# A change to a kernel

A Trainium2 kernel in raw Bass. Each change is traced through the code before it is run; then its result is given, and at the end why.

## The inputs

From the reference program:

~~~python
D_MODEL = 1024
BATCH = 1
SEQ = 512
DEPTH = 2
DEC_BATCH = 8
DEC_SEQ = 1
PAST_LEN = 4096
PAGE_SIZE = 128
N_HEADS = 8
N_KV = 2
HPG = N_HEADS // N_KV
HEAD_DIM = 64
CMP_BLOCK = 32
CMP_STRIDE = 16
CMP_HIDDEN = 64
SEL_BLOCK = 64
N_SEL = 16
WINDOW = 512
QBLOCK = 64
D_A = D_MODEL // 4
CONV_A = 3
D_C = D_MODEL // 4
CONV_C = 31
N_BUCKETS = 32
MAX_DIST = 128
N_MEM = 256
X_HEADS = 4
X_HEAD_DIM = 128
D_FF = -(-8 * D_MODEL // (3 * 256)) * 256
Q_W = N_HEADS * HEAD_DIM
KV_W = 6 * N_KV * HEAD_DIM
NG_W = 3 * N_HEADS
A_W = 3 * D_A
C_W = 2 * D_C
MG_W = 3 * D_MODEL
P_IN = Q_W + KV_W + NG_W + A_W + C_W + MG_W
SPLITS = (Q_W, Q_W + KV_W, Q_W + KV_W + NG_W, Q_W + KV_W + NG_W + A_W, Q_W + KV_W + NG_W + A_W + C_W)
NEG_INF = -1e30
SEL_FORCE = 1e6
SEL_NEG = -1e9
RMS_EPS = 1e-6
LN_EPS = 1e-5
kernel_name = 'hybrid_nsa_shortconv_conformer_decoder_step'
~~~

The reference program's inputs, by name, type and shape:

~~~text
x_prompt: float32 [1, 512, 1024]
x_sample: float32 [8, 1, 1024]
mem_prompt: float32 [1, 256, 1024]
cache_kv: float32 [2, 320, 128, 4, 2, 64]
page_table: int32 [8, 32]
cache_win: float32 [2, 8, 512, 2, 2, 64]
state_conv_a: float32 [2, 8, 2, 256]
state_conv_c: float32 [2, 8, 30, 256]
cache_mem: float32 [2, 8, 256, 2, 4, 128]
rel_bias: float32 [32, 8]
norm_g: float32 [2, 6, 1024]
mem_norm_g: float32 [2, 1024]
w_in: float32 [2, 1024, 5656]
conv_a_w: float32 [2, 3, 256]
conv_c_w: float32 [2, 31, 256]
conv_c_b: float32 [2, 256]
conv_c_ln_g: float32 [2, 256]
conv_c_ln_b: float32 [2, 256]
cmp_w1: float32 [2, 2, 2048, 64]
cmp_b1: float32 [2, 2, 64]
cmp_w2: float32 [2, 2, 64, 64]
cmp_b2: float32 [2, 2, 64]
cmp_pe: float32 [2, 2, 32, 64]
w_nsa_out: float32 [2, 512, 1024]
w_a_out: float32 [2, 256, 1024]
w_c_out: float32 [2, 256, 1024]
w_o: float32 [2, 1024, 1024]
w_xq: float32 [2, 1024, 512]
w_xkv: float32 [2, 1024, 1024]
w_xo: float32 [2, 512, 1024]
w_ffn_in: float32 [2, 1024, 5632]
w_ffn_out: float32 [2, 2816, 1024]
~~~

## The kernel

This version passes the check below. Parts that the changes do not touch are left out, as marked.

~~~python
from contextlib import ExitStack, contextmanager
import numpy as np
import concourse.bass as bass
from concourse import mybir
F32 = mybir.dt.float32
F32R = mybir.dt.float32r
I32 = mybir.dt.int32
U32 = mybir.dt.uint32
ALU = mybir.AluOpType
ACT = mybir.ActivationFunctionType
AX = mybir.AxisListType
P = 128
D_MODEL = 1024
KC = D_MODEL // P
SEQ = 512
NB = 8
TOK = SEQ + NB
HALF = TOK // 2
# ... lines 19 to 23 left out
N_HEADS, N_KV, HD = 8, 2, 64
HPG = N_HEADS // N_KV
# ... lines 26 to 43 left out
U_MIX, U_MG, U_OUT, U_WO, U_XKV, U_XQ, U_XO, U_FI, U_FO, U_END = 0, 20, 44, 52, 60, 68, 72, 80, 124, 148
RING = 4
SLOTS = 4
GATES = U_OUT - U_MG
EARLY = 16
# ... lines 49 to 60 left out
def shape_constants():
# ... lines 62 to 67 left out
    rows = np.concatenate([
# ... lines 69 to 90 left out
def build(nc, A, O):
# ... lines 92 to 94 left out
    def sem(name):
        s = owner[-1].enter_context(nc.semaphore(name))
        sems.append(s)
        return s
# ... lines 99 to 107 left out
                def _(e):
                    e.dma_reset()
                    for s in sems[first:]:
                        e.sem_clear(s)
# ... lines 112 to 118 left out
    with stack:
        xT = sb(stack, "xT", [P, KC, TOK])
        act_hi_at = (nc.sbuf_base + 31) // 32 * 32
        act_hi = sb(stack, "act_hi", [P, KC, TOK], F32R)
        act_lo_at = (nc.sbuf_base + 31) // 32 * 32
        act_lo = sb(stack, "act_lo", [P, KC, TOK], F32R)
        act_f = nc.alloc_sbuf_tensor_at("act_f", [P, KC, TOK], F32, offset=act_hi_at)
        room = nc.alloc_sbuf_tensor_at("room", [P, KC, TOK], F32, offset=act_lo_at)
        w_raw = sb(stack, "w_raw", [P, RING, KC * P])
        w_hi_at = (nc.sbuf_base + 31) // 32 * 32
        w_hi = sb(stack, "w_hi", [P, 2, KC * P], F32R)
        w_lo = sb(stack, "w_lo", [P, 2, KC * P], F32R)
        ident = sb(stack, "ident", [P, P])
# ... lines 132 to 143 left out
        pg = stack.enter_context(nc.psum_tensor("pg", [P, 2, 2, 512], F32))
        pn = stack.enter_context(nc.psum_tensor("pn", [P, 2, 512], F32))
        pa = [stack.enter_context(nc.psum_tensor(f"pa{i}", [P, 512], F32)) for i in range(2)]
# ... lines 147 to 151 left out
        raw_full = [sem(f"raw_full{i}") for i in range(RING)]
        whi_ready, w_ready = sem("whi_ready"), sem("w_ready")
# ... lines 154 to 162 left out
        def unit_parts(v):
# ... lines 164 to 177 left out
            if u < U_WO:
                col = slice(P * (u - U_OUT), P * (u - U_OUT) + P)
# ... lines 180 to 199 left out
        def copies(v):
            u = v % U_END
            return 2 if u < 4 else 4 if U_OUT <= u < U_WO else 1
        def landed(v):
            return 16 * sum(copies(x) for x in range(v % RING, v + 1, RING))
        def tile_of(v):
            L, u = divmod(v, U_END)
            assert not U_MG <= u < U_OUT
            u = u if u < U_FO else U_FO + (u - U_FO) // 3
# ... lines 209 to 215 stand in the diff
            for v in range(lo, min(hi, V_ALL)):
                if v >= RING:
                    if is_split(v - RING):
                        e.wait_ge(w_ready, split_at[v - RING] + 1)
                    else:
                        e.wait_ge(unit_done, v - RING + 1)
                for dst, src in unit_parts(v):
                    e.dma_start(dst, src).then_inc(raw_full[v % RING], 16)
        def split_hi(e, v):
            if v >= V_ALL or not is_split(v):
                return
            n = split_at[v]
            e.wait_ge(raw_full[v % RING], landed(v))
            if n >= 2:
                e.wait_ge(unit_done, SPLIT[n - 2] + 1)
            dst, src = w_hi[:, n % 2, :], w_raw[:, v % RING, :]
            (e.copy(dst, src) if e is nc.scalar else e.tensor_copy(dst, src)).then_inc(whi_ready, 1)
        def split_lo(e, v):
            if v >= V_ALL or not is_split(v):
                return
            n = split_at[v]
            e.wait_ge(whi_ready, n + 1)
            e.tensor_tensor(w_lo[:, n % 2, :], w_raw[:, v % RING, :], w_hi[:, n % 2, :].bitcast(F32), ALU.subtract).then_inc(w_ready, 1)
        def whole(e, v):
            e.wait_ge(raw_full[v % RING], landed(v))
# ... lines 241 to 248 left out
        def unit_pe(e, v, operand, k0=0, kn=KC, first=True, last=True, widths=(HALF, HALF), chunk=None):
            if is_split(v):
                s = split_at[v]
                e.wait_ge(w_ready, s + 1)
# ... lines 253 to 271 left out
        class Norm:
# ... lines 273 to 278 left out
            def gain(self, c):
                at = V_GAIN + KC * self.k + c
                return vecs_all[:, self.L, at:at + 1]
            def square_of(self, c):
                return self.sq[:, 0 if c == 0 else 1 + (c - 1) % (SLOTS - 1), :]
            def act_square(self, e, c, src):
# ... lines 285 to 289 left out
                dst = self.square_of(c)
                e.activation(halves(dst) if len(src.shape) == 3 else dst, src, ACT.Square).then_inc(sq_ready, 1)
# ... lines 292 to 318 left out
            def dve_scaled(self, e, c, src):
# ... lines 320 to 324 left out
                e.scalar_tensor_tensor(self.t[:, n % SLOTS, :], src, self.gain(c), self.bc, ALU.mult, ALU.mult).then_inc(t_ready, 1)
            def end_post(self, e, c):
                n = KC * self.i + c
                e.wait_ge(t_ready, n + 1)
                e.tensor_tensor(xT[:, c, :], xT[:, c, :], self.t[:, n % SLOTS, :], ALU.add).then_inc(ended[n % 2], 1)
# ... lines 330 to 332 left out
            def act_high(self, e, c):
                e.activation(act_hi[:, c, :], xT[:, c, :], ACT.Copy, scale=self.gain(c)).then_inc(hi_ready, 1)
            def dve_low(self, e, c):
                e.wait_ge(hi_ready, KC * self.i + c + 1)
                e.scalar_tensor_tensor(act_lo[:, c, :], xT[:, c, :], self.gain(c), act_hi[:, c, :].bitcast(F32), ALU.mult, ALU.subtract).then_inc(lo_ready, 1)
# ... lines 338 to 376 left out
        def convert_hi(e, n, dst, src, scale=1.0):
            e.activation(dst, src, ACT.Copy, scale=scale).then_inc(op_hi, 1)
        def convert_lo(e, n, dst, src, high, scale=1.0):
            e.wait_ge(op_hi, n + 1)
            e.scalar_tensor_tensor(dst, src, scale, high.bitcast(F32), ALU.mult, ALU.subtract).then_inc(op_lo, 1)
        def mix_stage(block, L, S):
# ... lines 383 to 387 left out
            w1l, w2l, w2z, ng_l, ng_h, ng_r, ng_mm, ng_th, ng_sc = S["mix_sems"]
# ... lines 389 to 409 left out
            def _(e):
                if L == 0:
                    for c in range(1, KC - 1):
                        N.pool_acc(e, c)
                    N.pool_rstd(e)
                else:
                    e.wait_ge(unit_done, v0)
                e.memset(w2[:], 0.0).then_inc(w2z, 1)
            @block.scalar
            def _(e):
                if L == 0:
                    split_hi(e, 0)
                    split_hi(e, 1)
                    for c in range(KC):
                        N.act_high(e, c)
                        N.act_square(e, c, xT[:, c, :])
                for u in range(1, U_MG):
                    split_hi(e, v0 + u + 1)
                e.wait_ge(ng_l, 16)
                e.copy(ng_hi[:], ng_raw[:]).then_inc(ng_h, 1)
                e.wait_ge(ng_sc, 1)
                e.activation(th[:], th[:], ACT.Tanh, scale=0.5).then_inc(ng_th, 1)
# ... lines 432 to 456 left out
            def _(e):
                for u in range(U_MG):
                    unit_pe(e, v0 + u, (act_hi, act_lo), chunk=N.low_chunk if u == 0 else late_tail(N) if u == 1 else None)
                    if u == 1:
                        N.pe_spread(e)
                e.wait_ge(ng_r, 1)
                for k in range(KC):
                    wk = slice(k * P, (k + 1) * P)
                    for n, (w, x) in enumerate(((ng_lo, act_hi), (ng_hi, act_lo), (ng_hi, act_hi))):
                        for h in range(2):
                            mm = e.matmul(pa[h][:, 0:HALF], w[:, wk], x[:, k, h * HALF:(h + 1) * HALF],
                                          start=k == 0 and n == 0, stop=k == KC - 1 and n == 2)
                mm.then_inc(ng_mm, 1)
# ... lines 470 to 480 left out
        def layer_buffers(L):
            S = {"b4": ExitStack(), "b3": ExitStack(), "b2": ExitStack(), "mix_sems": mix_sems[L],
# ... lines 483 to 498 left out
        with phase_semaphores(), ExitStack() as scope:
# ... lines 500 to 524 left out
            with nc.Block() as block:
                @block.sync
                def _(e):
# ... lines 528 to 530 left out
                    for dst, src in ((ident[:], C["ident"]), (rows_oh[:], C["rows"]), (line1h[:], C["line"]), (grp[:], C["grp"]),
                                     (ov[:], C["ov"]), (iota[:], C["iota"]), (jrow[:], C["jrow"]), (flip[:], C["flip"])):
                        e.dma_start(dst, src.ap()).then_inc(ld, 16)
# ... lines 534 to 560 left out
                def _(e):
                    e.memset(minus_half[:], -0.5).then_inc(fill, 1)
                    e.wait_ge(fill, 1)
                    e.wait_ge(m_sqs, 3)
                    e.tensor_tensor(m_rstd[:], m_ms[:], minus_half[:, 0:2], ALU.pow).then_inc(m_pow, 1)
                @block.scalar
                def _(e):
                    e.wait_ge(ldx, 48)
                    for t in range(2):
                        if t:
                            e.wait_ge(m_sqs, 1)
                        e.activation(m_sq[:], m_nat[:, t, :], ACT.Square, accum_out=m_ms[:, t:t + 1]).then_inc(m_sqs, 1)
                @block.vector
                def _(e):
# ... lines 575 to 598 left out
                    for t in range(5):
                        w = P if t < 4 else NB
                        for q in range(2):
                            e.wait_ge(tr_done, n + 1)
                            src = pa[n % 2][:].rearrange("p (c w) -> p c w", c=4)[:, :, 0:w]
                            e.tensor_copy(xT[:, 4 * q:4 * q + 4, P * t:P * t + w], src).then_inc(tr_used, 1)
# ... lines 605 to 650 left out
        S = layer_buffers(0)
        with nc.Block() as block:
            mix_stage(block, 0, S)
        for L in range(DEPTH):
          with phase_semaphores():
            S["cm_in"] = sem("cm_in")
            S["ffn_sems"] = sem("th_f"), sem("hf"), sem("lo_f"), sem("t1_f"), sem("t2_f")
            pem, cbs = sem("pem"), sem("cbs")
            vecs = vecs_all[:, L]
# ... lines 660 to 666 stand in the diff
            gate_n = sb(upto_b2, f"gate_n{L}", [P, QT, NG_W])
            with ExitStack() as scope:
# ... lines 669 to 677 left out
                with nc.Block() as block:
                    @block.sync
                    def _(e):
# ... lines 681 to 690 left out
                        e.dma_start(o_layer("kv_prompt").rearrange("o i (t p) k g d -> p (o i t) (k g d)", p=P), nat[:, 0:4, 0:512]).then_inc(outs, 16)
                        e.dma_start(o_layer("win_prompt").rearrange("o i (t p) k g d -> p (o i t) (k g d)", p=P), nat[:, 0:4, 512:768]).then_inc(outs, 16)
                        e.dma_start(o_layer("kv_sample").rearrange("o b i k g d -> (o b i) (k g d)"), nat[0:NB, 4, 0:512]).then_inc(outs, 16)
                        e.dma_start(o_layer("win_sample")[:, :, WINDOW - 1:WINDOW].rearrange("o b w k g d -> (o b w) (k g d)"), nat[0:NB, 4, 512:768]).then_inc(outs, 16)
# ... lines 695 to 733 left out
                    def _(e):
                        e.activation(th[:], z[:, Z_C + 2:Z_C + 4, :], ACT.Tanh, scale=0.5).then_inc(tanh_c, 1)
                        n = 0
                        for t in range(5):
                            w = P if t < 4 else NB
                            for q in range(2):
                                e.wait_ge(nt_done, n + 1)
                                mm = e.copy(nat[0:w, t, 512 * q:512 + 256 * q], pa[n % 2][0:w, 0:512 - 256 * q])
                                if q == 1 and t < 4:
                                    mm = e.copy(gate_n[:, t, :], pa[n % 2][:, 256:256 + NG_W])
                                mm.then_inc(nt_used, 1)
# ... lines 745 to 752 stand in the diff
                            mm = e.copy(cb[:, i:i + 1], src)
                        mm.then_inc(cbs, 1)
                    @block.vector
                    def _(e):
# ... lines 757 to 759 left out
                        e.tensor_tensor(u_a[:, :, CA - 1:], z[:, Z_A + 4:Z_A + 6, :], z[:, Z_A:Z_A + 2, :], ALU.mult).then_inc(ua_ready, 1)
                        e.wait_ge(tanh_c, 1)
                        e.scalar_tensor_tensor(u_c[:, :, CC - 1:], th[:], 1.0, z[:, Z_C:Z_C + 2, :], ALU.add, ALU.mult).then_inc(uc_ready, 1)
# ... lines 763 to 802 left out
            NCH = SEQ // STRIDE
            with phase_semaphores(), ExitStack() as outer:
              with ExitStack() as scope:
                ck = sb(outer, "ck", [P, NCH])
                cv = sb(outer, "cv", [NCH, P])
# ... lines 808 to 815 left out
                N0 = S["norm0"]
                def side_by_side(e, kv):
                    for q in range(2):
                        for g in range(2):
# ... lines 820 to 825 stand in the diff
                        for tt in range(5):
                            w, at_ = (P, tt * P) if tt < 4 else (NB, SEQ)
                            cut = ident[:] if tt < 4 else ident[:, P - NB:P]
                            mm = e.matmul(N0.bc[:, at_:at_ + w], N0.r[:, tt:tt + 1].broadcast_to([P, P]), cut, start=True, stop=True)
                        mm.then_inc(rn_bc, 1)
                        e.wait_ge(pr_used, 8)
                        for kv in range(2):
                            for i in range(8):
                                mm = e.matmul(pg[:, 0, 0, kv * 64:(kv + 1) * 64], w1[:, kv, i, :], pairs[:, i, 2 * kv:2 * kv + 2, :],
                                              start=i == 0, stop=i == 7)
                        mm.then_inc(comp, 1)
                        e.wait_ge(hid, 1)
                        e.matmul(pa[0][:, 0:NCH], w2[:, 0, :], pairs[:, 0, 0, :], start=True, stop=True)
                        e.matmul(pa[1][0:NCH, 0:P], pairs[:, 0, 1, :], w2[:, 1, :], start=True, stop=True).then_inc(cmp2, 1)
# ... lines 840 to 845 stand in the diff
                            e.copy(second[g * 64:(g + 1) * 64, :, 0:NCH], src[64:128, :, g, :]).then_inc(half2, 1)
                        e.wait_ge(pre, 1)
                        e.activation(thp[:], first[:, :, 0:NCH], ACT.Tanh, scale=0.5).then_inc(thd, 1)
                        e.wait_ge(cmp2, 1)
                        e.activation(ck[:], pa[0][:, 0:NCH], ACT.Identity, bias=vecs[:, V_B2:V_B2 + 1]).then_inc(ck_ready, 1)
                    @block.vector
                    def _(e):
                        link = lambda i: dve_chain(e, i)
                        link(e.memset(second[:], 0.0))
# ... lines 855 to 860 stand in the diff
                            link(e.tensor_copy(first[g * 64:(g + 1) * 64, :, 0:NCH], src[0:64, :, g, :]))
                        e.wait_ge(half2, 2)
# ... lines 863 to 868 left out
                        e.tensor_tensor(cv[:], pa[1][0:NCH, 0:P], b2row[0:NCH, :], ALU.add).then_inc(cv_ready, 1)
              with ExitStack() as scope:
                toep_h = sb(scope, "toep_h", [P, 2, SEQ])
                s_lg = sb(scope, "s_lg", [P, 2, 2, SEQ])
# ... lines 873 to 877 left out
                pT = sb(scope, "pT", [P, 2, 2, SEQ])
                pTc = sb(scope, "pTc", [NCH, 2, P])
                toep_l = [sem("toep_l0"), sem("toep_l1")]
                logit, lg_read, expd, ptr, ptr_used, pv, o_read = (sem(n) for n in (
                    "logit", "lg_read", "expd", "ptr", "ptr_used", "pv", "o_read"))
                probs, ptc_used, gate_half, gate_read, gate_ev = (sem(n) for n in ("probs", "ptc_used", "gate_half", "gate_read", "gate_ev"))
                NG, GSLOT, EACH = EARLY, 4, 2
                g_out = [sem(f"g_out{i}") for i in range(GSLOT)]
                STEPS = 2 * QT
                NSTEP = STEPS * HPG
                vg = L * U_END + U_MG
                def step(n):
                    i, k = divmod(n, STEPS)
                    g, t = divmod(k, QT)
                    return i, g, t, n % 2, slice(g * HD, (g + 1) * HD), (t + 1) * P, 7 + 8 * t
                def quanta(n):
                    return range(min(EACH * (n + 1), 4 * NG), min(EACH * (n + 2), 4 * NG))
                def finished(n):
                    first = 0 if n == 0 else EACH * n + 1
                    last = 4 * NG if n == NSTEP - 1 else min(EACH * (n + 1) + 1, 4 * NG)
                    return range(first, last)
                def gate_slot(u):
                    return z[:, Z_A + u % GSLOT, :]
                with nc.Block() as block:
                    @block.sync
# ... lines 903 to 908 stand in the diff
                                u, part = divmod(j, 4)
# ... lines 910 to 916 stand in the diff
                        for slot in range(GSLOT):
                            e.wait_ge(g_out[slot], 16 * (NG // GSLOT))
                        e.wait_ge(outs, 16 * 11)
                    @block.tensor
                    def _(e):
                        def score(n):
                            i, g, t, s, r, w, nc_ = step(n)
                            if n:
                                e.wait_ge(lg_read, n)
                                if n >= 2:
# ... lines 927 to 933 stand in the diff
                            e.wait_ge(probs, n + 1)
                            if n:
                                e.wait_ge(ptr_used, 2 * n)
                                e.wait_ge(ptc_used, n)
                            for b in range(2):
                                for kt in range(t + 1):
                                    e.transpose(pn[:, b, kt * P:(kt + 1) * P], s_lg[:, s, b, kt * P:(kt + 1) * P], ident[:])
                            e.transpose(pa[1][0:nc_, 0:P], s_cm[:, s, 0:nc_], ident[:]).then_inc(ptr, 1)
                        def values(n):
                            i, g, t, s, r, w, nc_ = step(n)
                            if n + 1 < NSTEP:
                                e.wait_ge(lg_read, n + 2)
# ... lines 946 to 970 stand in the diff
                                mm.then_inc(unit_done, 1)
                        e.wait_ge(ck_ready, 1)
# ... lines 973 to 976 left out
                        for n in range(NSTEP):
# ... lines 978 to 980 left out
                            for at_, j in enumerate(quanta(n)):
                                if at_ == 1:
# ... lines 983 to 987 left out
                    def _(e):
                        link = lambda x: dve_chain(e, x)
                        def read(n):
                            i, g, t, s, r, w, nc_ = step(n)
# ... lines 992 to 1001 left out
                        def normalise(n):
                            i, g, t, s, r, w, nc_ = step(n)
# ... lines 1004 to 1006 left out
                            head = i + g * HPG
# ... lines 1008 to 1011 left out
                            e.tensor_scalar(s_cm[:, s, 0:nc_], s_cm[:, s, 0:nc_], cf[:, 0:1], None, ALU.mult)
                            e.tensor_scalar(s_lg[:, s, 1, 0:w], s_lg[:, s, 1, 0:w], cf[:, 2:3], None, ALU.mult).then_inc(probs, 1)
                        def copy(n):
                            i, g, t, s, r, w, nc_ = step(n)
                            e.wait_ge(ptr, n + 1)
                            e.tensor_copy(pT[:, s, 1, 0:w], pn[:, 1, 0:w]).then_inc(ptr_used, 1)
# ... lines 1018 to 1024 stand in the diff
                                h, late = divmod(part, 2)
# ... lines 1026 to 1031 left out
                                else:
                                    e.wait_ge(unit_done, vg + u + 1)
                                half = slice(h * HALF, (h + 1) * HALF)
                                e.tensor_tensor(gate_slot(u)[:, half], pg[:, 1, h, 0:HALF], S["factor"][:, half], ALU.mult).then_inc(gate_read, 1)
                        read(0)
                        normalise(0)
                        for n in range(NSTEP):
                            copy(n)
                            if n + 1 < NSTEP:
                                read(n + 1)
                            gate_take(n)
# ... lines 1043 to 1048 stand in the diff
                            i, g, t, s, r, w, nc_ = step(n)
                            e.wait_ge(lg_read, n + 1)
                            for b in range(2):
                                e.activation(s_lg[:, s, b, 0:w], s_lg[:, s, b, 0:w], ACT.Exp, bias=nmx[:, s, b:b + 1], accum_out=den[:, s, 1 + b:2 + b])
                            e.activation(s_cm[:, s, 0:nc_], s_cm[:, s, 0:nc_], ACT.Exp, bias=nmx[:, s, 2:3], accum_out=den[:, s, 0:1]).then_inc(expd, 1)
                        def copy(n):
                            i, g, t, s, r, w, nc_ = step(n)
                            e.wait_ge(ptr, n + 1)
                            if n >= 2:
                                e.wait_ge(pv, n - 1)
                            e.copy(pT[:, s, 0, 0:w], pn[:, 0, 0:w]).then_inc(ptr_used, 1)
                            e.copy(pTc[0:nc_, s, :], pa[1][0:nc_, 0:P]).then_inc(ptc_used, 1)
                        def gates(n):
                            for j in finished(n):
# ... lines 1063 to 1068 left out
                                e.activation(gate_slot(u)[:, half], gate_slot(u)[:, half], ACT.Tanh, scale=0.5).then_inc(gate_ev, 1)
# ... lines 1070 to 1076 left out
            with phase_semaphores(), ExitStack() as scope:
# ... lines 1078 to 1080 left out
                sel = sb(scope, "sel", [P, NB, 8, 2, P])
# ... lines 1082 to 1087 left out
                place = (4, 5, 6, 7, 0, 1, 2, 3)
                wstag = at(f"wstag{L}", [P, 4, 512], F32, offset=x_at + 2 * REGION * 4)
                cv_at = (nc.sbuf_base + 31) // 32 * 32
                cv = sb(scope, "cvs", [P, NB, 2, P])
# ... lines 1092 to 1128 left out
                psT = sb(scope, "psT", [P, 2, 9, 16])
# ... lines 1130 to 1142 left out
                def conv_taps(e, lo, hi):
                    link = lambda i: dve_chain(e, i)
                    for x in range(lo, min(hi, TAPS)):
                        tap, c = x // 2, x % 2
                        w = vecs[:, V_CC + x:V_CC + x + 1]
                        for dst, src in ((y_c[:, c, 0:SEQ], u_c[:, c, tap:tap + SEQ]), (y_c[:, c, SEQ:], us_c[:, c, tap, :])):
                            if tap == 0:
                                link(e.tensor_scalar(dst, src, w, vecs[:, V_CB + c:V_CB + c + 1], ALU.mult, ALU.add))
                            else:
                                link(e.scalar_tensor_tensor(dst, src, w, dst, ALU.mult, ALU.add))
                kturn, kev, sdone, bq_s, q_mx, q_exp, q_p, q_tr, q_ev, q_pv = (sem(n) for n in (
                    "kturn", "kev", "sdone", "bq_s", "q_mx", "q_exp", "q_p", "q_tr", "q_ev", "q_pv"))
                WSTEPS, LAG = STEPS + NB, 5
                MEAN_AT, VAR_AT, SPREAD_AT = 12, 13, 14
# ... lines 1157 to 1163 stand in the diff
                    return (m - off) // 16 if m >= off and (m - off) % 16 == 0 and (m - off) // 16 < NB else None
                def fetch(e, n, which):
# ... lines 1166 to 1171 left out
                def evict(e, m, g, copy):
                    rows = slice(g * HD, (g + 1) * HD)
                    e.wait_ge(turned, m + 1)
                    if m < STEPS:
# ... lines 1176 to 1178 left out
                        src = pg[rows, 0, m % 2, :].rearrange("p (n i q) -> p q i n", i=8, q=2)
# ... lines 1180 to 1185 left out
                def keep_half(e, n, mine, part):
# ... lines 1187 to 1191 left out
                    for g in range(2):
                        dst = (first if part == 0 else second)[g * 64:(g + 1) * 64, :, t * P:(t + 1) * P]
# ... lines 1194 to 1199 left out
                def sel_rows(t):
                    return P if t != 6 else 64
# ... lines 1202 to 1218 left out
                with nc.Block() as block:
                    @block.sync
                    def _(e):
                        fetch(e, 0, (0, 1, 2, 3, 8, 9, 10, 11))
                        for n in range(1, NT):
                            fetch(e, n, range(16))
                        for b in range(NB):
                            if b % 4 == 0:
                                e.wait_ge(turned, 8 * (NT - 1 + b // 4))
                            e.dma_start(win[:, b], A["cache_win"][L:L + 1, b:b + 1].rearrange("l o (p t) k g d -> (l o p) t (k g d)", t=4)).then_inc(win_in[b // 4], 16)
                        for b in range(NB):
                            gather(e, b, 0)
                            load_units(e, vl + b + RING, vl + b + RING + 1)
                    @block.tensor
                    def _(e):
# ... lines 1234 to 1280 left out
                        def late_gate(j):
                            u, part = divmod(j, 4)
                            h, late = divmod(part, 2)
# ... lines 1284 to 1289 stand in the diff
                                mm = e.matmul(pg[:, 1, h, 0:HALF], w_raw[:, v % RING, k * P:(k + 1) * P], act_f[:, k, h * HALF:(h + 1) * HALF],
                                              start=k == 0, stop=k == KC - 1)
                            if part == 1:
                                mm.then_inc(late_half, 1)
                            if part == 3:
                                mm.then_inc(unit_done, 1)
                        def score_c(b):
                            e.wait_ge(ck_s, b + 1)
                            e.matmul(pa[0][0:64, 0:256], qpad[:, b, :], ck[:, b % 2, :], start=b == 0, stop=b == NB - 1, skip_group_check=True).then_inc(sc_s, 1)
# ... lines 1299 to 1342 left out
                        e.matmul(pg[:, 0, 1, 0:64], nat_new[:, 640:768], new8[:], start=False, stop=True, skip_group_check=True).then_inc(ocw_s, 1)
                        e.wait_ge(ocw_k, 1)
                        def ktile(m):
# ... lines 1346 to 1350 left out
                            for t in range(4 * hh, 4 * hh + 4):
                                rows, c0 = sel_rows(t), sel_cols(t) - 512 * hh
# ... lines 1353 to 1365 left out
                        def conv_mean():
                            e.wait_ge(yc_ready, 1)
                            e.wait_ge(late_read, 2 * LATE)
# ... lines 1369 to 1379 left out
                        def conv_spread():
                            e.wait_ge(dgcc, 1)
                            for h in range(2):
                                mm = e.matmul(pg[:, 1, h, 0:HALF], ones[:], diag_c[:, h * HALF:(h + 1) * HALF], start=True, stop=True)
                            mm.then_inc(rbc, 1)
                        def pturn(q):
# ... lines 1386 to 1388 left out
                            for t in range(8):
                                w, c0 = sel_rows(t), sel_cols(t)
                                e.transpose(pa[1][0:w, t * 16:(t + 1) * 16], sl[:, c0:c0 + w], ident[0:16, 0:16])
# ... lines 1392 to 1408 stand in the diff
                            late_gate(j)
                        for m in range(2 * NB + 1):
# ... lines 1411 to 1425 left out
                    def _(e):
                        e.wait_ge(msc, 1)
                        e.tensor_tensor(r_c[:], ms_c[:], minus_half[:], ALU.pow).then_inc(rc, 1)
                    @block.scalar
                    def _(e):
                        fetch(e, 0, (4, 5, 6, 7, 12, 13, 14, 15))
                        for m in range(WSTEPS + 8):
                            if m < WSTEPS:
                                evict(e, m, 0, e.copy)
# ... lines 1435 to 1440 stand in the diff
                            if (b := at_step(m, 28)) is not None:
                                e.wait_ge(cmp_s, b + 1)
# ... lines 1443 to 1450 left out
                        e.copy(pcT[:].rearrange("p t r -> p (t r)"), pn[:, 1, 128:256]).then_inc(w_ev, 1)
# ... lines 1452 to 1465 left out
                        e.activation(sq_c[:], y_c[:], ACT.Tanh, scale=0.5).then_inc(thv, 1)
                        exps(NQ - 1)
                    @block.vector
                    def _(e):
# ... lines 1470 to 1555 left out
                        for h in range(2):
# ... lines 1557 to 1559 left out
                            else:
                                e.wait_ge(late_half, 1)
                            e.tensor_tensor(late_slot(0)[:, half], pg[:, 1, h, 0:HALF], S["factor"][:, half], ALU.mult).then_inc(late_read, 1)
# ... lines 1563 to 1580 left out
                        def keep(q):
# ... lines 1582 to 1587 left out
                            e.tensor_copy(psT[0:NB, q % 2, 8, :], pa[1][0:NB, 128:144]).then_inc(q_ev, 1)
                        def late_take(u, h):
                            if h == 0:
                                e.wait_ge(late_half, u + 1)
# ... lines 1592 to 1594 left out
                            e.tensor_tensor(late_slot(u)[:, half], pg[:, 1, h, 0:HALF], S["factor"][:, half], ALU.mult).then_inc(late_read, 1)
# ... lines 1596 to 1600 left out
                        def conv_power():
# ... lines 1602 to 1608 left out
                            e.tensor_scalar(diag_c[:, SEQ:TOK], ident[:, 0:NB], r_c[:, 4:5], None, ALU.mult).then_inc(dgcc, 1)
# ... lines 1610 to 1655 left out
            with ExitStack() as scope:
# ... lines 1657 to 1700 left out
                with nc.Block() as block:
                    @block.sync
                    def _(e):
                        for m in range(KC):
                            for i in range(2):
                                e.dma_start(G[:, m + KC * i, :], gate_dram.ap()[m + KC * i]).then_inc(g_in[m], 16)
                        load_units(e, v0 + U_OUT + RING, v0 + U_WO + RING)
                        e.wait_ge(unit_done, v0 + U_WO)
                        e.dma_start(mem_f[:].rearrange("p c m -> p (c m)"), mem_dram.ap()).then_inc(mem_in, 16)
                        load_units(e, v0 + U_WO + RING, v0 + U_XO)
                        e.wait_ge(unit_done, v0 + U_XQ + 1)
                        for b in range(NB):
                            e.dma_start(cmem[:, b], A["cache_mem"][L:L + 1, b:b + 1].rearrange("l o (t p) k h d -> p (l o t) (k h d)", p=P)
                                        ).then_inc(S["cm_in"], 16)
                        load_units(e, v0 + U_XO, v0 + U_XO + RING)
                    @block.gpsimd
                    def _(e):
                        post_pool(e, N1, N2)
                    @block.scalar
                    def _(e):
                        for m in range(KC):
                            e.activation(room[:, m, :], room[:, m, :], ACT.Tanh, scale=0.5).then_inc(g_tanh, 1)
# ... lines 1723 to 1726 left out
                        for m in range(KC):
# ... lines 1728 to 1731 left out
                            e.copy(halves(Y[:, m, :]), out_tile(v)).then_inc(evacuated(v), 1)
                        def keep_kv(i):
                            v = v0 + U_XKV + i
                            e.wait_ge(unit_done, v + 1)
                            e.copy(kvT[:, i, :], pg[:, tile_of(v) % 2, 0, 0:N_MEM]).then_inc(evacuated(v), 1)
# ... lines 1737 to 1800 left out
            with phase_semaphores(), ExitStack() as scope:
                kvT, qx, ox, cmem, cm_in = S["kvT"], S["qx"], S["ox"], S["cmem"], S["cm_in"]
                sb(scope, "cmem_room", [P, NB, 2, 2 * XH * XD])
                with ExitStack() as inner:
# ... lines 1805 to 1815 left out
                    XSCALE = XD ** -0.5
# ... lines 1817 to 1819 left out
                    with nc.Block() as block:
                        @block.sync
                        def _(e):
                            e.wait_ge(mn_cp, 4)
                            e.dma_start(O["mem_kv_prompt"][L:L + 1].rearrange("l o (t p) k h d -> p (l o t) (k h d)", p=P), mnat[:]).then_inc(m_out, 16)
                            e.wait_ge(m_out, 16)
# ... lines 1826 to 1896 left out
                        def _(e):
                            for t in range(QT + 1):
                                if t < QT:
# ... lines 1900 to 1902 left out
                                    for h in range(XH):
                                        mm = e.activation(px[:, t % 2, h, :], pg[:, t % 2, h // 2, (h % 2) * N_MEM:(h % 2 + 1) * N_MEM], ACT.Exp,
                                                          scale=XSCALE, bias=mxx[:, t % 2, h:h + 1], accum_out=dnx[:, t % 2, h:h + 1])
# ... lines 1906 to 1977 left out
            if L + 1 < DEPTH:
                S = layer_buffers(L + 1)
# ... lines 1980 to 1982 left out
                def _(e):
                    load_units(e, v0 + U_XO + RING, v0 + U_END + RING)
                @block.gpsimd
                def _(e):
                    post_pool(e, N3, N4)
                    post_pool(e, N5, next0)
# ... lines 1989 to 2075 left out
                    def _(e):
                        split_hi(e, v0 + U_END + 1)
                        post_then_pre_act(e, N5, next0)
# ... lines 2079 to 2084 left out
                def _(e):
                    for n in range(10):
                        t, q = n // 2, n % 2
                        w = P if t < QT else NB
                        if n >= 2:
                            e.wait_ge(y_cp, n - 1)
                        for c in range(4):
                            mm = e.transpose(pa[n % 2][0:w, c * P:(c + 1) * P], xT[:, 4 * q + c, t * P:t * P + w], ident[:])
                        mm.then_inc(y_tr, 1)
                @block.vector
                def _(e):
                    for n in range(10):
                        t, q = n // 2, n % 2
                        w = P if t < QT else NB
                        e.wait_ge(y_tr, n + 1)
                        e.tensor_copy(rows_out[0:w, t, q * 512:(q + 1) * 512], pa[n % 2][0:w, :]).then_inc(y_cp, 1)
                @block.sync
                def _(e):
                    for t in range(QT):
                        e.wait_ge(y_cp, 2 * t + 2)
                        e.dma_start(O["y_prompt"].rearrange("o (t p) d -> t p (o d)", p=P)[t], rows_out[:, t, :]).then_inc(y_out, 16)
                    e.wait_ge(y_cp, 10)
                    e.dma_start(O["y_sample"].rearrange("b o d -> (b o) d"), rows_out[0:NB, QT, :]).then_inc(y_out, 16)
                    e.wait_ge(y_out, 16 * (QT + 1))
# ... lines 2109 to 2132 left out
~~~

## The check

Each version is built for the chip and then run in the instruction-level simulator with its race detector on. The run must end, and the outputs must be finite and agree with the reference within bounds. A version can fail by a data race, a semaphore race, a deadlock, NaN or inf, wrong values, a read of memory that it has not written, or a refusal by the build. The simulator fills memory that was never written with NaN and refuses most reads of bytes that still belong to an earlier tile.

## Change 1, to the kernel above

~~~diff
--- before.py
+++ after.py
@@ -209,7 +209,7 @@
             return L * TILES_L + (u if u < U_MG else u - GATES)
         def is_split(v):
             u = v % U_END
-            return not (U_MG <= u < U_WO or U_XKV <= u < U_XQ)
+            return not (U_MG + EARLY <= u < U_WO or U_XKV <= u < U_XQ)
         SPLIT = [v for v in range(V_ALL) if is_split(v)]
         split_at = {v: i for i, v in enumerate(SPLIT)}
         def load_units(e, lo, hi):
@@ -660,7 +660,7 @@
             w1l, w2l = S["mix_sems"][0:2]
             z, oac, u_c, us_c, w1, w2, b2row, cbias, gateT, k_new, nat_new, q_blk = (S[n] for n in (
                 "z", "oac", "u_c", "us_c", "w1", "w2", "b2row", "cbias", "gateT", "k_new", "nat_new", "q_blk"))
-            Z_K, Z_A, Z_C = 4, 10, 16
+            Z_K, Z_A, Z_X, Z_C = 4, 10, 14, 16
             upto_b2 = S["b2"]
             nat = sb(upto_b2, f"nat{L}", [P, 5, KV_W])
             ends = sb(upto_b2, f"ends{L}", [38, 2, 2 * P])
@@ -745,8 +745,6 @@
                                 n += 1
                         e.wait_ge(nt_used, 10)
                         e.copy(nat_new[:], nat[0:NB, 4, :]).then_inc(nt_used, 1)
-                        for c in range(KC):
-                            e.activation(act_f[:, c, :], xT[:, c, :], ACT.Copy, scale=S["norm0"].gain(c))
                         e.wait_ge(pem, 1)
                         for i in range(4):
                             src = pg[64:128, 1, 0, i:i + 1] if i % 2 else pg[0:64, 1, 0, i:i + 1]
@@ -820,6 +818,11 @@
                             src = z[g * HD:(g + 1) * HD, Z_K + kv, 0:SEQ].rearrange("p (n i q) -> p q i n", i=8, q=2)[:, q]
                             dst = pairs[q * HD:(q + 1) * HD, :, 2 * kv + g, :]
                             (e.copy(dst, src) if e is nc.scalar else e.tensor_copy(dst, src)).then_inc(pr_used, 1)
+                def cross_over(e, g):
+                    for i in range(HPG + 1):
+                        src = z[g * HD:(g + 1) * HD, i if i < HPG else Z_K + 4, 0:SEQ]
+                        dst = z[(1 - g) * HD:(2 - g) * HD, Z_X + i, 0:SEQ]
+                        e.copy(dst, src) if e is nc.scalar else e.tensor_copy(dst, src)
                 with nc.Block() as block:
                     @block.tensor
                     def _(e):
@@ -840,6 +843,7 @@
                     @block.scalar
                     def _(e):
                         side_by_side(e, 1)
+                        cross_over(e, 1)
                         e.wait_ge(comp, 1)
                         src = pg[:, 0, 0, 0:128].rearrange("p (k g n) -> p k g n", k=2, g=2)
                         for g in range(2):
@@ -855,6 +859,7 @@
                         side_by_side(e, 0)
                         e.wait_ge(rn_bc, 1)
                         e.tensor_copy(S["factor"][:], N0.bc)
+                        cross_over(e, 0)
                         e.wait_ge(comp, 1)
                         src = pg[:, 0, 0, 0:128].rearrange("p (k g n) -> p k g n", k=2, g=2)
                         for g in range(2):
@@ -903,6 +908,7 @@
                     def _(e):
                         for g in range(2):
                             e.dma_start(toep_h[:, g, :], toep_dram.ap()[g * HPG]).then_inc(toep_l[g], 16)
+                        load_units(e, vg + RING, vg + RING + 2)
                         for n in range(NSTEP):
                             i, g, t, _, _, _, _ = step(n)
                             for j in finished(n):
@@ -910,7 +916,8 @@
                                 if part == 3:
                                     e.wait_ge(gate_ev, 2 * u + 2)
                                     e.dma_start(gate_dram.ap()[u], gate_slot(u)).then_inc(g_out[u % GSLOT], 16)
-                                    load_units(e, vg + u + RING, vg + u + RING + 1)
+                                    if u + 2 < NG:
+                                        load_units(e, vg + u + RING + 2, vg + u + RING + 3)
                             if t == QT - 1 and i + 1 < HPG:
                                 e.wait_ge(lg_read, n + 1)
                                 e.dma_start(toep_h[:, g, :], toep_dram.ap()[i + 1 + g * HPG]).then_inc(toep_l[g], 16)
@@ -927,7 +934,8 @@
                                     e.wait_ge(o_read, n - 1)
                             q = z[r, i, t * P:(t + 1) * P]
                             e.matmul(pg[:, 0, 0, 0:w], q, z[r, Z_K + 2, 0:w], start=True, stop=True)
-                            e.matmul(pg[:, 0, 1, 0:w], q, z[r, Z_K + 4, 0:w], start=True, stop=True)
+                            x = slice((1 - g) * HD, (2 - g) * HD)
+                            e.matmul(pg[:, 0, 1, 0:w], z[x, Z_X + i, t * P:(t + 1) * P], z[x, Z_X + HPG, 0:w], start=True, stop=True)
                             e.matmul(pa[0][:, 2 * P:2 * P + nc_], q, ck[r, 0:nc_], start=True, stop=True).then_inc(logit, 1)
                         def turn(n):
                             i, g, t, s, r, w, nc_ = step(n)
@@ -946,25 +954,28 @@
                             e.wait_ge(ptr_used, 2 * n + 2)
                             if n:
                                 e.wait_ge(o_read, n)
+                            x = slice((1 - g) * HD, (2 - g) * HD)
                             out = pa[0][r, 0:P]
-                            for b in range(2):
-                                for kt in range(t + 1):
+                            for kt in range(t + 1):
+                                for b in range(2):
                                     col = 128 * (3 if b == 0 else 5) + g * HD
-                                    e.matmul(out, nat[:, kt, col:col + HD], pT[:, s, b, kt * P:(kt + 1) * P],
-                                             start=b == 0 and kt == 0, stop=False)
+                                    e.matmul(out if b == 0 else pa[0][x, 0:P], nat[:, kt, col:col + HD], pT[:, s, b, kt * P:(kt + 1) * P],
+                                             start=kt == 0, stop=b == 1 and kt == t, skip_group_check=True)
                             e.wait_ge(ptc_used, n + 1)
-                            e.matmul(out, cv[0:nc_, r], pTc[0:nc_, s, :], start=False, stop=True).then_inc(pv, 1)
+                            e.matmul(out, cv[0:nc_, r], pTc[0:nc_, s, :], start=False, stop=True, skip_group_check=True).then_inc(pv, 1)
                         def gate(j):
                             u, part = divmod(j, 4)
                             h, late = divmod(part, 2)
                             v = vg + u
+                            at_ = split_at[v]
                             if part == 0:
-                                whole(e, v)
+                                e.wait_ge(w_ready, at_ + 1)
                             if late == 0 and u:
                                 e.wait_ge(gate_read, 2 * u + h - 1)
                             for k in range(4 * late, 4 * late + 4):
-                                mm = e.matmul(pg[:, 1, h, 0:HALF], w_raw[:, v % RING, k * P:(k + 1) * P], act_f[:, k, h * HALF:(h + 1) * HALF],
-                                              start=k == 0, stop=k == KC - 1)
+                                for m, (w, x) in enumerate(((w_lo, act_hi), (w_hi, act_lo), (w_hi, act_hi))):
+                                    mm = e.matmul(pg[:, 1, h, 0:HALF], w[:, at_ % 2, k * P:(k + 1) * P], x[:, k, h * HALF:(h + 1) * HALF],
+                                                  start=k == 0 and m == 0, stop=k == KC - 1 and m == 2)
                             if part == 1:
                                 mm.then_inc(gate_half, 1)
                             if part == 3:
@@ -1018,7 +1029,10 @@
                         def keep(n):
                             i, g, t, s, r, w, nc_ = step(n)
                             e.wait_ge(pv, n + 1)
-                            e.tensor_copy(oac[r, i, t * P:(t + 1) * P], pa[0][r, 0:P]).then_inc(o_read, 1)
+                            x = slice((1 - g) * HD, (2 - g) * HD)
+                            at_q = slice(t * P, (t + 1) * P)
+                            link(e.tensor_copy(oac[r, i, at_q], pa[0][r, 0:P]))
+                            e.tensor_tensor(oac[r, i, at_q], pa[0][x, 0:P], oac[r, i, at_q], ALU.add).then_inc(o_read, 1)
                         def gate_take(n):
                             for j in finished(n):
                                 u, part = divmod(j, 4)
@@ -1043,6 +1057,11 @@
                             if n + 1 < NSTEP:
                                 normalise(n + 1)
                             keep(n)
+                    @block.gpsimd
+                    def _(e):
+                        for u in range(1, NG):
+                            split_hi(e, vg + u)
+                            split_lo(e, vg + u)
                     @block.scalar
                     def _(e):
                         def exps(n):
@@ -1157,7 +1176,7 @@
                 NQ = 4
                 vl = L * U_END + U_MG + EARLY
                 LATE = GATES - EARLY
-                late_half, late_read = sem("late_half"), sem("late_read")
+                late_half, late_read, operand_in = sem("late_half"), sem("late_read"), sem("operand_in")
                 def late_slot(u):
                     return room[:, u, :]
                 def at_step(m, off):
@@ -1284,6 +1303,8 @@
                             v = vl + u
                             if part == 0:
                                 whole(e, v)
+                            if j == 0:
+                                e.wait_ge(operand_in, KC)
                             if late == 0 and u:
                                 e.wait_ge(late_read, 2 * u + h - 1)
                             for k in range(4 * late, 4 * late + 4):
@@ -1392,17 +1413,15 @@
                             e.transpose(pa[1][0:NB, 128:144], newq[:, q % 2, :], ident[0:16, 0:16]).then_inc(q_tr, 1)
                         def values(q):
                             e.wait_ge(q_ev, q + 1)
-                            for g in range(2):
-                                out = pa[0][g * HD:(g + 1) * HD]
-                                for j in range(2):
-                                    b = 2 * q + j
-                                    at_b = slice(b * 4, b * 4 + 4)
-                                    e.matmul(out[:, at_b], nat_new[:, 384 + g * HD:384 + (g + 1) * HD], psT[0:NB, q % 2, 8, j * 8 + g * 4:j * 8 + g * 4 + 4],
-                                             start=q == 0 and j == 0, stop=False, skip_group_check=True)
-                                    for t in range(8):
-                                        rows = sel_rows(t)
-                                        mm = e.matmul(out[:, at_b], sel[0:rows, place[b], t, 1, g * HD:(g + 1) * HD],
-                                                      psT[0:rows, q % 2, t, j * 8 + g * 4:j * 8 + g * 4 + 4], start=False, stop=t == 7, skip_group_check=True)
+                            for j in range(2):
+                                b = 2 * q + j
+                                at_b = slice(b * 4, b * 4 + 4)
+                                for t in (8, 0, 1, 2, 3, 4, 5, 6, 7):
+                                    rows = NB if t == 8 else sel_rows(t)
+                                    for g in range(2):
+                                        val = nat_new[:, 384 + g * HD:384 + (g + 1) * HD] if t == 8 else sel[0:rows, place[b], t, 1, g * HD:(g + 1) * HD]
+                                        mm = e.matmul(pa[0][g * HD:(g + 1) * HD, at_b], val, psT[0:rows, q % 2, t, j * 8 + g * 4:j * 8 + g * 4 + 4],
+                                                      start=q == 0 and j == 0 and t == 8, stop=t == 7, skip_group_check=True)
                             mm.then_inc(q_pv, 1)
                         also = {MEAN_AT: conv_mean, VAR_AT: conv_variance, SPREAD_AT: conv_spread}
                         for j in range(4, 8):
@@ -1435,6 +1454,8 @@
                             for t in range(2):
                                 if (b := at_step(m, 12 + 8 * t)) is not None:
                                     keep_half(e, 2 * b + t, c_act, 1)
+                            if (c := at_step(m, 15)) is not None:
+                                e.activation(act_f[:, c, :], xT[:, c, :], ACT.Copy, scale=S["norm0"].gain(c)).then_inc(operand_in, 1)
                             if (b := at_step(m, 23)) is not None:
                                 e.wait_ge(pre_s, b + 1)
                                 e.activation(second[:, :, 0:2 * P], first[:], ACT.Tanh, scale=0.5).then_inc(th_s, 1)
~~~

### Trace

1. The hunks in diff order.
 - `is_split`: units U_MG..U_MG+15 become split.
 - `Z_X` = 14.
 - `act_f` activations removed from the scalar section of the block that copies `nat_new`.
 - `cross_over`: added on scalar and vector, writing z tiles 14..18.
 - Sync: loads 24, 25 moved to the block start, then a two-ahead schedule.
 - `score`: window logits use the other row half, into pg[:,0,1].
 - `values`: pa[0] rows r and x both used; `skip_group_check` added.
 - `gate`: three F32R products, wait on w_ready.
 - `keep`: copy, then add.
 - Gpsimd: splits of vg+1..vg+15.
 - New semaphore `operand_in`; `late_gate(0)` waits for KC.
 - Sample `values`: loop order changed.
 - Scalar: `act_f` written at offset 15 in the window loop.

2. Does unit vg get its split, given that gpsimd starts at u=1? The mix scalar loop runs `for u in range(1, U_MG): split_hi(e, v0 + u + 1)`. At u=19 this is v0+20 = vg, where it formerly returned at once. It waits for raw_full of slot 0 and for unit_done at SPLIT[n-2]+1, which is v0+19 (unit 18 done). PE reaches that. The matching `split_lo` call is in left-out lines; by symmetry of the lookahead it covers the same unit, but that is not shown. With it, w_ready reaches `split_at[vg]+1`.

3. Gpsimd splits, layer 0. For v=21, n-2 is unit 19, already done. For v=22, n-2 is unit 20, so unit_done >= 21 is needed. For v=35, unit_done >= 34. The w_hi and w_lo slot n%2 was last read by unit n-2, so each overwrite follows its last reader. `split_lo` waits whi_ready n+1 even on the same engine, which covers the cross-core caution for Pool. All operands are SBUF, legal for Pool.

4. Loads. At the start v=24 waits for split 20 and v=25 for split 21; Pool supplies the latter without any gate. After u=0, v=26 waits for split 22, which needs unit 20 done: true once gate_ev is 2. After u=7, v=33 waits for split 29, which needs unit 27: done. After u=13, v=39 waits for split 35, needing unit 33: done. Total range is 24..39, equal to the old 24..39. PE at u=6 needs v=26, loaded after u=0. No cycle forms. Toeplitz loads sit behind waits already met by completed units.

5. Could a raw_full wait be met by another unit's increments? v+4 is loaded only after w_ready for v, and Pool waited for raw_full before that. One unit per slot is in flight. The last four (36..39) are unsplit; their waits by `whole` and later loads on unit_done are as `load_units` selects. Sixteen extra split units keep the parity n%2 of later units.

6. Do the split gates read live operands? act_hi and act_lo were the operands of the mix matmuls. The removed activations wrote act_f, which aliases act_hi; leaving them would have destroyed act_hi, and they are gone. room aliases act_lo; its printed late_slot writes come in the later window block. Whether a left-out buffer sits at w_hi_at or act_lo_at during attention is not printed.

7. `cross_over`. g=1 on scalar reads z[64:128, 0..3 and 8, 0:512] and writes z[0:64, 14..18, 0:512]. g=0 on vector does the mirror. Sources 0..3, 8 and destinations 14..18 never meet; `side_by_side` reads 4 and 5. Gate slots are 10..13. Tiles 14, 15 and 16..19 fed u_a and u_c in the earlier block. Any further reader of them is in left-out lines. The copies have no increment, but the consumer is in the next Block, the same crossing on which `S["factor"]` relies.

8. `score`. For g=0, x is 64:128, lhsT z[64:128, 14+i], moving z[64:128, 18]; both hold rows 0:64 of tiles i and 8, so the product is unchanged. The row tiles differ from the neighbours' (r), yet the banks are pg[:,0,0], pg[:,0,1] and pa[0]. The Trainium skill's PSUM page forbids different row tiles accessing one bank at the same time; within one `score` call each bank gets one.

9. `values`, t=0. b=0 starts on rows r, b=1 starts and stops on rows x, then cv accumulates on r. Each start clears only its own two quadrants, so neither erases the other's partial sum. For t=3 the starts occur only at kt=0. K is 128 in the `nat` matmuls and `nc_` in the `cv` one, and column tiles differ. `lg_read` n+2 ensures the compressed logits of n+1 were read before PE writes pa[0].

10. `keep`. The copy writes oac rows r; `link` is the chain used elsewhere for dependent vector operations. The add has one PSUM input (pa[0][x]) and one SBUF input, so the two-SBUF-quadrant hazard does not arise. o_read rises on the second read; `score(n+2)` waits o_read n+1, so PE stays off pa[0] until both reads finish. oac = first part + window part, as before up to rounding.

11. `gate`. u=0: part 0 does k 0..3 with start at k=0, m=0; part 1 ends with stop at k=7, m=2; parts 2 and 3 repeat for h=1. gate_read waits are kept. F32R operands on both sides match the mix matmuls.

12. act_f moved. The scalar loop has WSTEPS+8 trips; `at_step(m, 15)` hits m=15, 31, ..., 127, and the existing offset 28 needs m=140, so 127 is within range. operand_in reaches 8. Can PE call `late_gate(0)` before turning step 127, which scalar's evict needs? The call for j=0..3 is left out; the printed j=4..7 calls follow the window work and ocw_k. A much earlier placement would deadlock, but no printed line shows it. Later late gates follow gate 0 on the in-order PE.

13. Sample `values`. t=8 comes first, with start for g=0 and g=1 at q=0, j=0 only. Each clears its own quadrants over the whole bank; columns of later b find clear bits and overwrite, then t=0..7 add. K is 8, 128 or 64, always from row 0, so row tiles overlap. The last matmul carries q_pv.

14. Weighing: no certain fault appears in the printed lines. The riskiest new accesses are the split weights in w_hi/w_lo, closed by `e.wait_ge(unit_done, SPLIT[n - 2] + 1)` and `e.wait_ge(w_ready, at_ + 1)`. Left-out aliases and the site of `late_gate(0)` hold the remaining risk. The forecast is a pass.

Verdict before the run: it passes the check (chance of passing: 73 in 100).

### Result

The version passed the check.

## Why change 1 passed

A near version read memory that it had not written, or went out of bounds:

~~~text
RuntimeError: Attempt to read data for sbuf tensor act_lo (id: 8) accessed memory that's potentially conflicting with
  - crossed_51 (line 127, 
~~~

From that version to this one (the hunks that bear on the fault; 3 others are left out):

~~~diff
--- before.py
+++ after.py
@@ -125,5 +125,4 @@
         act_f = nc.alloc_sbuf_tensor_at("act_f", [P, KC, TOK], F32, offset=act_hi_at)
         room = nc.alloc_sbuf_tensor_at("room", [P, KC, TOK], F32, offset=act_lo_at)
-        crossed = nc.alloc_sbuf_tensor_at("crossed", [P, HPG + 1, SEQ], F32, offset=act_lo_at)
         w_raw = sb(stack, "w_raw", [P, RING, KC * P])
         w_hi_at = (nc.sbuf_base + 31) // 32 * 32
@@ -662,5 +661,5 @@
             z, oac, u_c, us_c, w1, w2, b2row, cbias, gateT, k_new, nat_new, q_blk = (S[n] for n in (
                 "z", "oac", "u_c", "us_c", "w1", "w2", "b2row", "cbias", "gateT", "k_new", "nat_new", "q_blk"))
-            Z_K, Z_A, Z_C = 4, 10, 16
+            Z_K, Z_A, Z_X, Z_C = 4, 10, 14, 16
             upto_b2 = S["b2"]
             nat = sb(upto_b2, f"nat{L}", [P, 5, KV_W])
@@ -823,5 +822,5 @@
                     for i in range(HPG + 1):
                         src = z[g * HD:(g + 1) * HD, i if i < HPG else Z_K + 4, 0:SEQ]
-                        dst = crossed[(1 - g) * HD:(2 - g) * HD, i, :]
+                        dst = z[(1 - g) * HD:(2 - g) * HD, Z_X + i, 0:SEQ]
                         e.copy(dst, src) if e is nc.scalar else e.tensor_copy(dst, src)
                 with nc.Block() as block:
@@ -937,5 +936,5 @@
                             e.matmul(pg[:, 0, 0, 0:w], q, z[r, Z_K + 2, 0:w], start=True, stop=True)
                             x = slice((1 - g) * HD, (2 - g) * HD)
-                            e.matmul(pg[:, 0, 1, 0:w], crossed[x, i, t * P:(t + 1) * P], crossed[x, HPG, 0:w], start=True, stop=True)
+                            e.matmul(pg[:, 0, 1, 0:w], z[x, Z_X + i, t * P:(t + 1) * P], z[x, Z_X + HPG, 0:w], start=True, stop=True)
                             e.matmul(pa[0][:, 2 * P:2 * P + nc_], q, ck[r, 0:nc_], start=True, stop=True).then_inc(logit, 1)
                         def turn(n):
~~~

The split gates read `act_hi` and `act_lo` in the attention block, in `((w_lo, act_hi), (w_hi, act_lo), (w_hi, act_hi))`. Both must survive from the mix stage to the last early gate.

The near version broke this. Its `crossed` was allocated at `offset=act_lo_at` and is 5 × 512 × 4 = 10,240 bytes per partition, inside the 16,640 bytes (8 × 520 × 4) of `act_lo`. `cross_over` wrote it before the gates, and the message names a read of `act_lo` that conflicts with `crossed_51`. The reader is likely the `(w_hi, act_lo)` matmul; the message does not name it.

Here the destination is `dst = z[(1 - g) * HD:(2 - g) * HD, Z_X + i, 0:SEQ]`, tiles 14 to 18. The printed readers of 14 to 19, which make `u_a` and `u_c`, are in an earlier block. `cross_over` reads tiles 0 to 3 and 8, `side_by_side` reads 4 and 5, and gate slots are 10 to 13.

`act_hi` is kept because the early `act_f` writes are gone. They now run in the window block, and `late_gate(0)` waits for `operand_in` to reach 8.

The deciding rule comes from the message: the simulator refuses most reads under the old name of bytes taken over by an overlapping tensor and not written again under that name.

The trace in hindsight. The forecast was right. Steps 6 and 7 decided it: the removed activations "would have destroyed act_hi", and destinations 14 to 18 miss every source and the gate slots.



Step 6 left other tensors at `act_lo_at` open. Step 2 rested on an unprinted `split_lo` of unit `vg`. Step 12 rested on an unprinted call of `late_gate(0)`, and took the loop length from the existing offset 28. The pass settles these in the simulator: `act_lo` stays readable, `w_ready` advances, and `operand_in` reaches 8 without a deadlock.

The chip's handling of matmuls with differing row counts into `pa[0]`, touched in steps 9 and 13, was not run.

To carry over. When a change makes a later block read a buffer again, list every tensor that overlaps that buffer's bytes, at whatever offset it was allocated, and check that none is written between the buffer's last write and its new last read. Scratch moved into dead tiles of another buffer needs the same check against their last readers.
